# A change to a kernel

A Trainium2 kernel in Tile. Each change is traced through the code before it is run; then its result is given, and at the end why.

## The inputs

From the reference program:

~~~python
D_MODEL = 1024
BATCH = 1
SEQ = 2048
DEPTH = 1
GRID_W = 64
ATTN_HEADS = 8
HEAD_DIM = 64
ATTN_WIDTH = ATTN_HEADS * HEAD_DIM
WIN_ROWS = 8
WIN_COLS = 16
Q_COLS = 16
BAND_COLS = 2 * WIN_COLS
CONV_WIDTH = D_MODEL - ATTN_WIDTH
CONV_K = 31
IN_WIDTH = 3 * ATTN_WIDTH + 2 * CONV_WIDTH
N_EXPERTS = 16
EC_CAPACITY_FACTOR = 2
EXPERT_FF = 2048
NORM_EPS = 1e-6
kernel_name = "hybrid_natten_conformer_ec_moe_encoder"
_drawn_inputs = setup_inputs
def setup_inputs(seed: int = 0) -> dict:
    key = jax.random.key(seed)
    ks = jax.random.split(key, 20)
    f32 = jnp.float32
    nrm = lambda k, shape, scale: jax.random.normal(k, shape, f32) * scale
    gain = lambda k, shape: 1.0 + 0.02 * jax.random.normal(k, shape, f32)
    return {
        "x": jax.random.normal(ks[0], (BATCH, SEQ, D_MODEL), f32),
        "norm1_g": gain(ks[1], (DEPTH, D_MODEL)),
        "w_in": nrm(ks[2], (DEPTH, D_MODEL, IN_WIDTH), D_MODEL ** -0.5),
        "rpb": nrm(ks[3], (DEPTH, ATTN_HEADS, 2 * WIN_ROWS - 1, 2 * WIN_COLS - 1), 0.02),
        "conv_w": nrm(ks[4], (DEPTH, CONV_K, CONV_WIDTH), CONV_K ** -0.5),
        "conv_b": nrm(ks[5], (DEPTH, CONV_WIDTH), 0.02),
        "conv_ln_g": gain(ks[6], (DEPTH, CONV_WIDTH)),
        "conv_ln_b": nrm(ks[7], (DEPTH, CONV_WIDTH), 0.02),
        "attn_out_g": gain(ks[8], (DEPTH, ATTN_WIDTH)),
        "conv_out_g": gain(ks[9], (DEPTH, CONV_WIDTH)),
        "w_out": nrm(ks[10], (DEPTH, D_MODEL, D_MODEL), (2 * DEPTH * D_MODEL) ** -0.5),
        "norm2_g": gain(ks[11], (DEPTH, D_MODEL)),
        "w_router": nrm(ks[12], (DEPTH, D_MODEL, N_EXPERTS), D_MODEL ** -0.5),
        "w_gate": nrm(ks[13], (DEPTH, N_EXPERTS, D_MODEL, EXPERT_FF), D_MODEL ** -0.5),
        "w_up": nrm(ks[14], (DEPTH, N_EXPERTS, D_MODEL, EXPERT_FF), D_MODEL ** -0.5),
        "w_down": nrm(ks[15], (DEPTH, N_EXPERTS, EXPERT_FF, D_MODEL), (2 * DEPTH * EXPERT_FF) ** -0.5),
        "final_g": gain(ks[16], (D_MODEL,)),
    }
def setup_inputs(seed=0):
    import zlib
    import numpy as np
    out = dict(_drawn_inputs(seed))
    spreads = {}
    factors = {'norm1_g': 2.822,
     'rpb': 5.79,
     'conv_b': 3.305,
     'conv_ln_g': 4.918,
     'conv_ln_b': 5.644,
     'attn_out_g': 5.829,
     'conv_out_g': 5.747,
     'norm2_g': 5.831,
     'final_g': 2.859}
    for name, (base, spread) in spreads.items():
        noise = np.random.default_rng([zlib.crc32(name.encode()), seed]).standard_normal(out[name].shape)
        drawn = base * np.exp(spread * noise) if base else spread * noise
        out[name] = __import__('jax').numpy.asarray(drawn.astype(out[name].dtype))
    for name, factor in factors.items():
        out[name] = (out[name] * factor).astype(out[name].dtype)
    return out
~~~

## The kernel

This version passes the check below. Parts that the changes do not touch are left out, as marked.

~~~python
from contextlib import ExitStack
import concourse.bass as bass
import concourse.tile as tile
from concourse import mybir
from concourse.masks import make_identity
from concourse._compat import with_exitstack
F32 = mybir.dt.float32
F32R = mybir.dt.float32r
BF16 = mybir.dt.bfloat16
I32 = mybir.dt.int32
AF = mybir.ActivationFunctionType
ALU = mybir.AluOpType
AX = mybir.AxisListType
P = 128
T = 2048
D = 1024
H = 8
E = 16
FF = 2048
CAP = 256
EPS = 1e-6
NEG = -1.0e30
# ... lines 23 to 36 stand in the diff
PV_N = 144
C_ONES, C_TRI, C_IOTA, C_BASE, C_AUX = 0, 128, 256, 512, 528
C_N = 528 + 32
@with_exitstack
def kernel_body(
    ctx: ExitStack,
    tc: tile.TileContext,
    x: bass.AP,
    xT: bass.AP,
    w_in: bass.AP,
    tb: bass.AP,
    pv: bass.AP,
    rows: bass.AP,
# ... lines 50 to 56 left out
):
    nc = tc.nc
    ctx.enter_context(tc.manual_schedule())
    const = ctx.enter_context(tc.tile_pool(name="const", bufs=1))
    dram = ctx.enter_context(tc.tile_pool(name="dram", bufs=1, space=bass.MemoryType.DRAM))
# ... lines 62 to 64 left out
    big = ctx.enter_context(tc.tile_pool(name="big", bufs=N_SLOTS))
# ... lines 66 to 69 left out
    def slot(shape, dt=F32):
        return big.tile(shape, dt, tag="s", name=uid("s"))
    def e2(shape, dt=F32):
        return sm.tile(shape, dt, tag="e2", name=uid("e"))
    def col(n=1, dt=F32, tag="c"):
        return tiny.tile([P, n], dt, tag=f"{tag}{n}", name=uid("c"))
    def bank(shape, dt=F32):
        return psum.tile(shape, dt, tag="b", name=uid("b"))
    pe = [None]
    def mm(o, l, r, start, stop):
        pe[0] = nc.tensor.matmul(o, l, r, start=start, stop=stop)
    def tr(o, i, idt):
        pe[0] = nc.tensor.transpose(o, i, idt)
    def load(dst, src):
        i = nc.sync.dma_start(dst, src)
        tc.add_manual_dep(
            i.ins, pe[0].ins.name, mybir.DependencyInfo(mybir.DependencyClass.Sync, mybir.DependencyReason.DATA),
            reason="load order",
        )
    def mm3(o, lh, ll, rh, rl, start, stop):
        mm(o, lh, rh, start, False)
        mm(o, lh, rl, False, False)
        mm(o, ll, rh, False, stop)
    def split(hi, lo, src):
        nc.scalar.activation(hi, src, AF.Copy)
        nc.vector.tensor_tensor(lo, src, hi.bitcast(F32), op=ALU.subtract)
    ident = const.tile([P, P], F32, name="ident")
    make_identity(nc, ident)
    pv_sb = const.tile([P, PV_N], F32, tag="pv", name="pv_sb")
# ... lines 99 to 117 stand in the diff
    h2_scr = dram.tile([T, D], F32, name="h2_scr")
    hT = []
    def load_xT(c):
        ts_ = []
        for dh in range(2):
            t = slot([P, 4, 512])
            nc.sync.dma_start(
                t, xT[dh * 512 : (dh + 1) * 512, c * 512 : (c + 1) * 512].rearrange("(a p) t -> p a t", p=P)
            )
            ts_.append(t)
        return ts_
    def load_x(c):
        ts_ = []
        for hf in range(2):
            t = slot([P, 2, D])
            r0 = c * 512 + hf * 256
            nc.sync.dma_start(t, x[r0 : r0 + 256, :].rearrange("(a p) d -> p a d", p=P))
            ts_.append(t)
        return ts_
    def norm_scale(xs):
        ms = col(4, tag="ms")
        for j in range(4):
            t = xs[j // 2][:, j % 2, :]
            nc.scalar.activation(t, t, AF.Square, accum_out=ms[:, j : j + 1])
        return rsqrt_mean(ms, D, 4)
    def spread(r):
        rb = bank([P, 512])
        for j in range(4):
            tr(rb[:, j * P : (j + 1) * P], r[:, j : j + 1].to_broadcast([P, P]), ident)
        return rb
    def norm_apply(c, xt, rb):
        parts = [(slot([P, 4, 512], F32R), slot([P, 4, 512], F32R)) for _ in xt]
        def rest(k):
            dh, bs = k // 2, slice(2 * (k % 2), 2 * (k % 2) + 2)
            hi, lo = parts[dh]
            eng = nc.gpsimd if k == POOL_LO and c else nc.vector
            eng.tensor_tensor(out=lo[:, bs], in0=xt[dh][:, bs], in1=hi[:, bs].bitcast(F32), op=ALU.subtract)
        for k in range(4):
            dh, b = divmod(k, 2)
            v = xt[dh]
            for a in range(2 * b, 2 * b + 2):
                g = pv_sb[:, PV_G1 + dh * 4 + a : PV_G1 + dh * 4 + a + 1]
                nc.vector.scalar_tensor_tensor(v[:, a, :], v[:, a, :], g, rb, op0=ALU.mult, op1=ALU.mult)
            bs = slice(2 * b, 2 * b + 2)
            nc.scalar.activation(parts[dh][0][:, bs], v[:, bs], AF.Copy)
            if k:
                rest(k - 1)
        rest(3)
        hT.append(parts)
    def load_w(*cols):
        raw = const.tile([P, 8, 256], F32, tag="ab", name=uid("raw"))
        n = 256 // len(cols)
        for s, f0 in enumerate(cols):
# ... lines 171 to 174 left out
    def split_w(raw, s, eng=None):
        w = slot([P, 2, 8, P], F32R)
        v = raw[:, :, s * P : (s + 1) * P]
        nc.scalar.activation(w[:, 0], v, AF.Copy)
        (eng or nc.gpsimd).tensor_tensor(out=w[:, 1], in0=v, in1=w[:, 0].bitcast(F32), op=ALU.subtract)
        return w
    def proj(ps, w, c, permute=False):
        for d in range(8):
# ... lines 183 to 186 left out
            mm3(ps, w[:, 0, d, :], w[:, 1, d, :], rh, rl, d == 0, d == 7)
    fill, later = [], []
    now, credit = [0], [0.0]
    def pump(t):
        now[0] += t
        credit[0] += t
        while fill and credit[0] >= fill[0][0]:
            cost, f = fill.pop(0)
# ... lines 195 to 198 left out
        while later and later[0][0] <= now[0]:
            later.pop(0)[1]()
    def conv_block(i, u):
        a = slot([P, T])
        tap_w = lambda k: pv_sb[:, PV_CW + i * 31 + k : PV_CW + i * 31 + k + 1]
        def first():
            nc.vector.tensor_scalar(
                a, u, tap_w(15), pv_sb[:, PV_CB + i : PV_CB + i + 1], op0=ALU.mult, op1=ALU.add
            )
        def tap(k):
            sh = k - 15
            s, e = max(0, -sh), T - max(0, sh)
            nc.vector.scalar_tensor_tensor(
                a[:, s:e], u[:, s + sh : e + sh], tap_w(k), a[:, s:e], op0=ALU.mult, op1=ALU.add
            )
        def to_tokens(b):
            ps = bank([P, 4, P])
            for j in range(4):
                tr(ps[:, j, :], a[:, (b * 4 + j) * P : (b * 4 + j + 1) * P], ident)
            st = e2([P, 4, P])
            nc.scalar.activation(st, ps, AF.Copy)
            nc.scalar.dma_start(dw_scr[b, :, :, i * P : (i + 1) * P], st)
# ... lines 221 to 223 left out
        return [(1.3, first)] + [(2.3, lambda k=k: tap(k)) for k in range(31) if k != 15] + [(0, finish)]
    def a_or_g(w, c):
        ps = bank([P, 512])
        proj(ps, w, c)
        return ps
    def gate_a(i, u, wa, wg, c, between=None):
        pg = a_or_g(wg, c)
        sg = e2([P, 512])
# ... lines 232 to 235 left out
        nc.vector.tensor_tensor(u[:, c * 512 : (c + 1) * 512], pa, sg, op=ALU.mult)
    def q_part(b, w, c):
        ps = bank([P, 512])
        proj(ps, w, c, permute=True)
        hi, lo = e2([P, 512], F32R), e2([P, 512], F32R)
        nc.scalar.activation(hi, ps, AF.Copy, scale=0.125)
        nc.vector.scalar_tensor_tensor(lo, ps, 0.125, hi.bitcast(F32), op0=ALU.mult, op1=ALU.subtract)
        cs = slice(c * 512, (c + 1) * 512)
        nc.sync.dma_start(qh_scr[b * P : (b + 1) * P, cs].bitcast(F32), hi.bitcast(F32))
        nc.sync.dma_start(ql_scr[b * P : (b + 1) * P, cs].bitcast(F32), lo.bitcast(F32))
    def k_part(b, w, c):
        ps = bank([P, 512])
        proj(ps, w, c)
        hi, lo = e2([P, 512], F32R), e2([P, 512], F32R)
        split(hi, lo, ps)
        cs = slice(c * 512, (c + 1) * 512)
        nc.sync.dma_start(kh_scr[b * P : (b + 1) * P, cs].bitcast(F32), hi.bitcast(F32))
        nc.sync.dma_start(kl_scr[b * P : (b + 1) * P, cs].bitcast(F32), lo.bitcast(F32))
    def v_part(hh, wh, wl, t):
        c, j = divmod(t, 4)
        ps = bank([P, 256])
        for d in range(8):
# ... lines 258 to 271 stand in the diff
        for scr, o in ((qh_scr, (h % 2) * 64), (ql_scr, (1 - h % 2) * 64)):
# ... lines 273 to 279 stand in the diff
            load(kl.bitcast(F32), kl_scr[h * 64 : (h + 2) * 64, :].bitcast(F32))
# ... lines 281 to 296 stand in the diff
        kind, i = jobs[n]
        if kind == "a":
            raws[n] = load_w(2048 + i * P, 1536 + i * P)
        elif kind == "v":
            raws[n] = load_w(1024 + i * 256)
        elif i % 2 == 0:
            raws[n] = raws[n + 1] = load_w(512 * (kind == "k") + i * P)
    def prepare(n):
        kind, i = jobs[n]
        raw = raws.pop(n)
        if kind == "v":
            wh, wl = slot([P, 8, 256], F32R), slot([P, 8, 256], F32R)
            nc.scalar.activation(wh, raw, AF.Copy)
            nc.gpsimd.tensor_tensor(out=wl, in0=raw, in1=wh.bitcast(F32), op=ALU.subtract)
            ws[n] = (wh, wl)
# ... lines 312 to 327 left out
    u = slot([P, T])
# ... lines 329 to 341 left out
    for n, (kind, i) in enumerate(jobs):
        if n + 1 < len(jobs):
            fetch(n + 1)
        w = ws.pop(n)
        if kind == "a":
            u = slot([P, T])
        for c in range(4):
            if c == 2 and n + 1 < len(jobs):
                prepare(n + 1)
            if kind == "a":
                gate_a(i, u, w[1], w[0], c)
                pump(9.4)
            elif kind == "v":
                if i == 1 and c == 3:
                    break
                for t in range(4):
                    v_part(i, *w, c * 4 + t)
                    pump(2.5)
                if i == 1:
                    if c == 0:
# ... lines 362 to 375 stand in the diff
        ymv[c] = col(8, tag="mv")
        load(ys[c], dw_scr[c])
    def conv_stats(c, t):
        bst = col(6, tag="bs")
        nc.vector.bn_stats(bst, ys[c][:, t])
        nc.vector.bn_aggr(ymv[c][:, 2 * t : 2 * t + 2], bst)
    def conv_rstd(c):
        ymv[c, "r"] = rsqrt_mean(ymv[c].rearrange("p (r k) -> p r k", k=2)[:, :, 1], 1.0, 4)
    def conv_norm(c, t):
        y = ys[c][:, t]
        nc.vector.tensor_scalar(
            y, y, ymv[c][:, 2 * t : 2 * t + 1], ymv[c, "r"][:, t : t + 1], op0=ALU.subtract, op1=ALU.mult
        )
        nc.gpsimd.tensor_tensor(out=y, in0=y, in1=ln_gb[:, 0], op=ALU.mult)
        nc.gpsimd.tensor_tensor(out=y, in0=y, in1=ln_gb[:, 1], op=ALU.add)
    def conv_store(c):
        nc.gpsimd.dma_start(y_scr[c], ys[c])
    def wo_load(b):
        raw = slot([P, 2, D])
        load(raw, w_out[b * 256 : (b + 1) * 256, :].rearrange("(e p) f -> p e f", p=P))
        wo[b] = [None, None, raw]
    def wo_lead(b, s, k):
        if wo[b][0] is None:
            wo[b][0:2] = slot([P, 2, D], F32R), slot([P, 2, D], F32R)
        hi, lo, raw = (v[:, s, k * 512 : (k + 1) * 512] for v in wo[b])
        nc.gpsimd.tensor_scalar(hi, raw, pv_sb[:, PV_OG + b * 2 + s : PV_OG + b * 2 + s + 1], None, op0=ALU.mult)
    def wo_rest(b, s, k):
# ... lines 403 to 421 stand in the diff
        khv = kh.rearrange("p (r c) -> p r c", c=64)[:, r0 : r0 + nr, c0 : c0 + ncol]
# ... lines 423 to 488 stand in the diff
    def stage_y(t):
        ym[t] = e2([P, 512])
        nc.sync.dma_start(ym[t], y_scr[t // 4, :, t % 4])
    def stage_z(t):
        nc.scalar.activation(ym[t], ym[t], AF.Silu)
# ... lines 494 to 510 stand in the diff
            m = slot([P, 2, 2, 4, P], F32R)
            mc[t], mc[t + 1] = m[:, 0], m[:, 1]
        m = mc[t]
        ps = bank([P, 4, P])
# ... lines 515 to 531 stand in the diff
            r2s[t] = rsqrt_mean(ss[:, 0:1], D)
    def stage_h(t):
        xt = xm[t]
        nc.sync.dma_start(acc[t * P : (t + 1) * P, :], xt[:, 0])
        nc.vector.scalar_tensor_tensor(xt[:, 1], xt[:, 0], r2s.pop(t), g2, op0=ALU.mult, op1=ALU.mult)
        nc.sync.dma_start(h2_scr[t * P : (t + 1) * P, :], xt[:, 1])
    def stage_d(t):
        xt = xm.pop(t)
        if t % 2 == 0:
            hts[t] = slot([P, 2, 8, P])
            hts[t + 1] = hts[t][:, 1]
            hts[t] = hts[t][:, 0]
        ht = hts[t]
        for b in range(2):
            ps = bank([P, 4, P])
            for j in range(4):
                tr(ps[:, j, :], xt[:, 1, (b * 4 + j) * P : (b * 4 + j + 1) * P], ident)
            if b == 0:
                nc.scalar.activation(ht[:, 0:4], ps, AF.Copy)
            else:
                nc.vector.tensor_copy(ht[:, 4:8], ps)
    def stage_r(t):
        ht = hts.pop(t)
        lg = bank([P, E])
        for d in range(8):
            mm(lg, ht[:, d], wr[:, d, :], d == 0, d == 7)
        mx = col()
        nc.vector.tensor_reduce(mx, lg, axis=AX.X, op=ALU.max)
        ex = col(E, tag="ex")
        nc.vector.tensor_scalar(ex, lg, mx, None, op0=ALU.subtract)
        nc.gpsimd.tensor_tensor(out=ex, in0=euler, in1=ex, op=ALU.pow)
        exs[t] = ex
    def stage_s(t):
        ex = exs.pop(t)
        sx = col()
        nc.vector.tensor_reduce(sx, ex, axis=AX.X, op=ALU.add)
        rx = col()
        nc.vector.reciprocal(rx, sx)
        nc.vector.tensor_scalar(aff[:, t, :], ex, rx, None, op0=ALU.mult)
    row0, rk, wins = [], [], {}
    def stage_k(t):
        if t == 0:
            row0.append(slot([P, 16, P]))
            rk.append(bank([P, 16]))
            mm(rk[0], ones16, zero16, True, False)
        a = aff[:, t, 0:1]
        ps = bank([P, P])
        tr(ps, a.to_broadcast([P, P]), ident)
        row = row0[0][:, t]
        nc.scalar.activation(row, ps, AF.Copy)
        w = []
        for k in range((t + 7) // 8):
            n = min(8, t - 8 * k)
            g = e2([P, 8, P], BF16)
            nc.vector.tensor_scalar(
                g[:, :n], row0[0][:, 8 * k : 8 * k + n], a, None, op0=ALU.is_lt, op1=ALU.add,
                accum_out=cnt[:, t, k : k + 1],
            )
            w += [g[:, j] for j in range(n)]
        eq, g = e2([P, P]), e2([P, P], BF16)
        nc.vector.scalar_tensor_tensor(eq, row, a, tri, op0=ALU.is_equal, op1=ALU.mult)
        nc.vector.scalar_tensor_tensor(g, row, a, eq, op0=ALU.is_lt, op1=ALU.add)
        wins[t] = w + [g]
    def stage_l(t):
# ... lines 596 to 602 stand in the diff
    for c in range(4):
        o = 12 * c
        on(o, lambda c=c: conv_load(c))
        for t in range(4):
            on(o + 7 + t, lambda c=c, t=t: conv_stats(c, t))
            on(o + 12 + t, lambda c=c, t=t: conv_norm(c, t))
        on(o + 10, lambda c=c: conv_rstd(c))
        on(o + 16, lambda c=c: conv_store(c))
    for b in range(4):
        on((58, 66, 90, 106)[b], lambda b=b: wo_load(b))
        for n in range(4):
# ... lines 614 to 655 stand in the diff
    nc.vector.tensor_copy(small[:, 0 : 2 * P], cs_t[:, C_ONES : C_ONES + 2 * P])
    ones16, tri = small[:, 0:P], small[:, P : 2 * P]
    levels = const.tile([P, 15], I32, name="levels")
    nc.vector.tensor_copy(levels, cs_t[:, C_IOTA + 1 : C_IOTA + 16])
    zero16 = small[:, 2 * P : 2 * P + 16]
    nc.vector.memset(zero16, 0.0)
    cnt = const.tile([P, 16, 2], F32, name="cnt")
    nc.vector.memset(cnt, 0.0)
    def gate_parts(ts_, e0, g):
        rest = e2([P, 16, g])[:, ts_]
        av = aff[:, ts_, e0 : e0 + g]
        gv = [aux[:, ts_, e0 : e0 + g, 2 + k] for k in range(3)]
        nc.vector.tensor_copy(gv[0], av)
        nc.vector.tensor_tensor(rest, av, gv[0], op=ALU.subtract)
        nc.vector.tensor_copy(gv[1], rest)
        nc.vector.tensor_tensor(gv[2], rest, gv[1], op=ALU.subtract)
    def route(e0, g, bits):
        thr = const.tile([P, g], I32, name=uid("thr"))
# ... lines 674 to 677 left out
        def offer(b, nb):
# ... lines 679 to 682 left out
            nc.vector.tensor_tensor(
                cand, thr[:, :].unsqueeze(1).to_broadcast([P, k, g]), lv[:, :].unsqueeze(2).to_broadcast([P, k, g]),
                op=ALU.bitwise_or,
            )
            ge = e2([P, k, g, 16], BF16)
            nc.vector.tensor_tensor(
                ge, aff[:, :, e0 : e0 + g].rearrange("p t e -> p e t").unsqueeze(1).to_broadcast([P, k, g, 16]),
                cand.bitcast(F32).unsqueeze(3).to_broadcast([P, k, g, 16]), op=ALU.is_ge,
            )
            red = tiny.tile([P, k, g], BF16, tag=f"red{e0}", name=uid("rd"), bufs=2)
            with nc.allow_low_precision("counts up to 16"):
                nc.vector.tensor_reduce(red, ge, axis=AX.X, op=ALU.add)
            state["red"] = red
        def count(b, nb):
            tot = bank([P, (1 << nb) - 1, g])
            mm(tot, ones16, state["red"], True, True)
            state["tot"] = tot
        def take(b, nb):
# ... lines 701 to 704 left out
            with nc.allow_low_precision("counts up to 15"):
                nc.vector.tensor_reduce(keep, kf.rearrange("p k g -> p g k"), axis=AX.X, op=ALU.add)
# ... lines 707 to 709 left out
        while b:
            nb = min(bits, b)
            b -= nb
            def step(b=b, nb=nb, prev=prev):
                if prev is None:
# ... lines 715 to 721 left out
        def choose():
            take(*prev)
            sel = e2([P, 2, 17, g], BF16)
            state["sel"] = sel
            for k, op in ((0, ALU.is_gt), (1, ALU.is_equal)):
                nc.vector.tensor_tensor(
                    sel[:, k, 0:16], av, thr.bitcast(F32).unsqueeze(1).to_broadcast([P, 16, g]), op=op,
                )
            nc.vector.memset(sel[:, :, 16], 0.0)
        def before():
            sel = state["sel"]
            pre = bank([P, 2, 17, g])
            mm(pre, tri, sel, True, False)
            for t in range(16):
                mm(
                    pre[:, :, t + 1 : 17], ones16, sel[:, :, t].unsqueeze(2).to_broadcast([P, 2, 16 - t, g]),
# ... lines 738 to 740 left out
        def place():
# ... lines 742 to 744 left out
            pg, pe_, ke = e2([P, 16, g]), e2([P, 16, g]), e2([P, 16, g])
            nc.vector.scalar_tensor_tensor(pg, pre[:, 0, 0:16], -BIG, sel[:, 0, 0:16], op0=ALU.add, op1=ALU.mult)
            nc.vector.tensor_tensor(pe_, pre[:, 1, 0:16], ngt[:, :].unsqueeze(1).to_broadcast([P, 16, g]), op=ALU.add)
            nc.vector.scalar_tensor_tensor(ke, pe_, float(CAP), sel[:, 1, 0:16], op0=ALU.is_lt, op1=ALU.mult)
            nc.vector.scalar_tensor_tensor(pe_, pe_, -BIG, ke, op0=ALU.add, op1=ALU.mult)
            nc.vector.scalar_tensor_tensor(slots[:, :, e0 : e0 + g], pg, BIG, pe_, op0=ALU.add, op1=ALU.add)
            gate_parts(slice(0, 16), e0, g)
        return steps + [(choose, before), (place, lambda: None)]
    ids, gates, hot = {}, {}, {}
    def one_hot(e, ts_):
        if e not in hot:
            hot[e] = slot([P, 16, 256], BF16)
        for t in ts_:
            nc.vector.tensor_scalar(hot[e][:, t], iota, slots[:, t, e : e + 1], None, op0=ALU.is_equal)
    def make_list(e):
        oh = hot.pop(e)
        lp = bank([P, 2, 8])
        for hf in range(2):
            for t in range(16):
                mm(lp[:, hf, 0:5], oh[:, t, hf * P : (hf + 1) * P], aux[:, t, e, :], t == 0, t == 15)
        ls = col(12, tag="ls")
        l3 = ls.rearrange("p (h k) -> p h k", h=2)
        nc.vector.tensor_copy(l3[:, :, 0:5], lp[:, :, 0:5])
        idx = [col(1, I32, tag="idx") for _ in range(2)]
        for hf in range(2):
            nc.vector.scalar_tensor_tensor(
                idx[hf], l3[:, hf, 0:1], float(P), l3[:, hf, 1:2], op0=ALU.mult, op1=ALU.add
            )
        gt = col(2, tag="gt")
        nc.vector.tensor_tensor(gt, l3[:, :, 3], l3[:, :, 4], op=ALU.add)
        nc.vector.tensor_tensor(gt, gt, l3[:, :, 2], op=ALU.add)
        ids[e], gates[e] = idx, gt
    xs_raw, xsT = {}, {}
    def gather_rows(dst, src, idx):
        for hf in range(2):
            nc.gpsimd.indirect_dma_start(
                out=dst[:, hf, :], out_offset=None, in_=src,
                in_offset=bass.IndirectOffsetOnAxis(ap=idx[hf][:, :1], axis=0),
            )
    def gather(e):
        xs_raw[e] = slot([P, 2, D])
        gather_rows(xs_raw[e], h2_scr[:, :], ids[e])
    def turn(e, b):
        if b == 0:
            xsT[e] = (slot([P, 8, 256], F32R), slot([P, 8, 256], F32R))
        hi, lo = xsT[e]
        ps = bank([P, 2, 256])
        for hf in range(2):
            for j in range(2):
                d = b * 2 + j
                tr(ps[:, j, hf * P : (hf + 1) * P], xs_raw[e][:, hf, d * P : (d + 1) * P], ident)
        split(hi[:, b * 2 : b * 2 + 2], lo[:, b * 2 : b * 2 + 2], ps)
    raw_w, hl_w = {}, {}
    def load_part(u, part):
        e, k = divmod(u, 8)
        fs = slice(k * 256, (k + 1) * 256)
        if part < 2:
            raw = slot([P, 8, 256])
            load(raw, (w_gate, w_up)[part][e][:, fs].rearrange("(d p) f -> p d f", p=P))
        else:
            raw = slot([P, 2, D])
            load(raw, w_down[e][fs, :].rearrange("(c p) m -> p c m", p=P))
        raw_w[u, part] = raw
    def split_part(u, part, k):
        if k == 0:
            shape = [P, 8, 256] if part < 2 else [P, 2, D]
            hl_w[u, part] = (slot(shape, F32R), slot(shape, F32R))
        split(*(v.rearrange("p a b -> p (a b)")[:, k * 1024 : (k + 1) * 1024] for v in (*hl_w[u, part], raw_w[u, part])))
        if k == 1 and 0 < u < NU - 2:
            load_part(u + 2, part)
    hid = {}
    accs = {}
    def up_chunk(e, j):
        u = e * 8 + j // 2
        xh, xl = xsT[e]
        fs = slice((j % 2) * P, (j % 2 + 1) * P)
        ps = bank([P, 2, 256])
        for i in range(2):
            wh, wl = hl_w[u, i]
            for d in range(8):
                mm3(ps[:, i], wh[:, d, fs], wl[:, d, fs], xh[:, d], xl[:, d], d == 0, d == 7)
        return ps
    def act_chunk(e, j, ps):
        s = e2([P, 256])
        nc.scalar.activation(s, ps[:, 0], AF.Silu)
        nc.vector.tensor_tensor(s, s, ps[:, 1], op=ALU.mult)
        h = e2([P, 2, 256], F32R)
        split(h[:, 0], h[:, 1], s)
        hid[e, j] = h
    def down_chunk(e, j):
        if j == 0:
            accs[e] = [bank([P, 512]) for _ in range(4)]
        h = hid.pop((e, j))
        wh, wl = hl_w[e * 8 + j // 2, 2]
        for m in range(2):
            ms = slice(m * P, (m + 1) * P)
            for n in range(2):
                ns = slice(n * 512, (n + 1) * 512)
                mm3(
                    accs[e][m * 2 + n], h[:, 0, ms], h[:, 1, ms], wh[:, j % 2, ns], wl[:, j % 2, ns],
                    j == 0, j == 15,
                )
    def finish_expert(e):
        eo = slot([P, 2, D])
        for m in range(2):
            for n in range(2):
                dst = eo[:, m, n * 512 : (n + 1) * 512]
                g = gates[e][:, m : m + 1]
                if n == 0:
                    nc.scalar.activation(dst, accs[e][m * 2 + n], AF.Copy, scale=g)
                else:
                    nc.vector.tensor_scalar(dst, accs[e][m * 2 + n], g, None, op0=ALU.mult)
            nc.gpsimd.indirect_dma_start(
                out=acc[:, :], out_offset=bass.IndirectOffsetOnAxis(ap=ids[e][m][:, :1], axis=0),
                in_=eo[:, m, :], in_offset=None, compute_op=ALU.add,
# ... lines 860 to 866 stand in the diff
        if t + 3 < 16:
# ... lines 868 to 894 stand in the diff
            stage_k(t - 2)
        stage_c(t, 1)
        if t >= 1:
            stage_r(t - 1)
        if t >= 2:
            stage_l(t - 2)
        if t >= 11:
            load_part(*((0, 0), (0, 1), (0, 2), (1, 0), (1, 1))[t - 11])
    base = e2([P, 48])
    nc.sync.dma_start(base, cst[:, C_BASE : C_BASE + 48])
    load_part(1, 2)
    stage_h(15)
    tables = const.tile([P, 4 * D], BF16, tag="ab", name="tables")
    iota = tables[:, 0:256]
    aux = tables[:, 256 : 256 + 16 * E * 5].rearrange("p (t e k) -> p t e k", t=16, e=E)
    slots = tables[:, 256 + 16 * E * 5 : 256 + 16 * E * 7].bitcast(F32).rearrange("p (t e) -> p t e", e=E)
# ... lines 911 to 913 left out
    nc.vector.tensor_copy(
        aux[:, :, :, 0:2], base[:, 16:48].rearrange("p (t k) -> p t k", k=2).unsqueeze(2).to_broadcast([P, 16, E, 2]),
    )
    stage_k(14)
    gate_parts(slice(0, 15), 0, 1)
# ... lines 919 to 925 left out
    c0 = col(16, tag="ct")
    nc.vector.tensor_tensor(c0, cnt[:, :, 0], cnt[:, :, 1], op=ALU.add)
    nc.vector.tensor_tensor(c0, base[:, 0:16], c0, op=ALU.subtract)
    nc.vector.tensor_tensor(slots[:, :, 0], c0, rk[0], op=ALU.add)
    one_hot(0, range(16))
    gate_parts(slice(15, 16), 0, 1)
# ... lines 932 to 937 left out
    for part in range(3):
        load_part(2, part)
    todo, early = {}, {}
    def at(j, f, when=todo):
        when.setdefault(j, []).append(f)
    def steps_at(j, steps):
        for k, (f, g) in enumerate(steps):
            at(j + k, f)
            at(j + k + 1, g, early)
# ... lines 947 to 949 left out
    def final_load(t):
        y = slot([P, 2, D])
        nc.sync.dma_start(y[:, 0], acc[t * P : (t + 1) * P, :])
        fin[t] = y
    def final_norm(t):
        y = fin[t]
        ss = col(2, tag="ss")
        nc.scalar.activation(y[:, 1], y[:, 0], AF.Square, accum_out=ss[:, 0:1])
        fin[t, "r"] = rsqrt_mean(ss[:, 0:1], D)
    def final_store(t):
        y = fin.pop(t)
        nc.vector.scalar_tensor_tensor(y[:, 1], y[:, 0], fin.pop((t, "r")), last["fg"], op0=ALU.mult, op1=ALU.mult)
        nc.sync.dma_start(out[t * P : (t + 1) * P, :], y[:, 1])
    last = {}
    def last_begin():
        last["fg"] = slot([P, D])
        nc.sync.dma_start(last["fg"], rows[T : T + D].partition_broadcast(P))
        last["mine"] = slot([P, 2, D])
        gather_rows(last["mine"], acc[:, :], ids[E - 1])
    for e in range(1, E):
        j = (e - 1) * 16 + {1: 9, 2: 10}.get(e, 4)
        at(j, lambda e=e: one_hot(e, range(8)))
        at(j + 1, lambda e=e: one_hot(e, range(8, 16)))
        at(j + 2, lambda e=e: make_list(e))
        at(j + 2, lambda e=e: gather(e))
        for b in range(4):
            at(e * 16 - 2 + b // 2, lambda e=e, b=b: turn(e, b))
    at((E - 1) * 16 + 1, last_begin)
    for t in range(16):
        j = (E - 1) * 16 + 2 + t * 3 // 4
        at(j, lambda t=t: final_load(t))
        at(j + 1, lambda t=t: final_norm(t))
        at(j + 2, lambda t=t: final_store(t))
    for jj in range(E * 16 + 1):
        e, j = divmod(jj, 16)
        u = jj // 2
        ps = up_chunk(e, j) if e < E else None
        for f in early.pop(jj, []):
# ... lines 988 to 990 left out
        if jj:
            down_chunk(*divmod(jj - 1, 16))
# ... lines 993 to 996 left out
        for f in todo.pop(jj, []):
# ... lines 998 to 1002 left out
    mine, fg = last["mine"], last["fg"]
    res = slot([P, 2, D])
    for m in range(2):
        ss = col(2, tag="fs")
        for n in range(2):
            ns = slice(n * 512, (n + 1) * 512)
            nc.vector.scalar_tensor_tensor(
                mine[:, m, ns], accs[e][m * 2 + n], gates[e][:, m : m + 1], mine[:, m, ns], op0=ALU.mult, op1=ALU.add
# ... lines 1011 to 1021 left out
def _bias_index():
# ... lines 1023 to 1026 left out
    for cv, ncol in enumerate(CV_COLS):
        cb, c0 = ((0, 0), (1, 8), (3, 40))[cv]
        off = TB_OFF[cv]
        for rv, nr in enumerate(RV_ROWS):
            rg, r0 = ((0, 0), (1, 4), (3, 20))[rv]
            q_r, q_c = (rg * 8 + qr)[:, None, None], (cb * 16 + qc)[:, None, None]
            k_r, k_c = (r0 + np.arange(nr))[None, :, None], (c0 + np.arange(ncol))[None, None, :]
            rs = np.clip(q_r - 4, 0, 24)
            cs = np.clip(q_c - 8, 0, 48)
            ok = (k_r >= rs) & (k_r < rs + 8) & (k_c >= cs) & (k_c < cs + 16)
            at = (k_r - q_r + 7) * 31 + (k_c - q_c + 15)
# ... lines 1038 to 1100 left out
~~~

## The check

Each version is built for the chip and then run in the instruction-level simulator with its race detector on. The run must end, and the outputs must be finite and agree with the reference within bounds. A version can fail by a data race, a semaphore race, a deadlock, NaN or inf, wrong values, a read of memory that it has not written, or a refusal by the build. The simulator fills memory that was never written with NaN and refuses most reads of bytes that still belong to an earlier tile. Tile gives a tile its slot at its first write; tiles of one tag take their slots in the order in which the code first writes them, while other ready work may be reordered; a deadlock over slots is found when the kernel is built.

## Change 1, to the kernel above

~~~diff
--- before.py
+++ after.py
@@ -23,14 +23,14 @@
 BIG = 1024.0
 EULER = 2.718281828459045
 N_SLOTS = 22
-PT_DVE = 2
-PT_END = 116
+NORM_POOL = 2
 POOL_LO = 1
 LAG = 9
 RG = [(0, 0, 12), (1, 4, 16), (1, 12, 16), (2, 20, 12)]
 RV_ROWS = [12, 16, 12]
 CB = [(0, 0, 24), (1, 8, 32), (1, 24, 32), (2, 40, 24)]
 CV_COLS = [24, 32, 24]
+CBO = [0, 3, 1, 2]
 TB_OFF = [0, 1920, 960]
 TB_W = 3200
 PV_G1, PV_CW, PV_CB, PV_OG = 0, 8, 132, 136
@@ -99,19 +99,22 @@
     nc.sync.dma_start(pv_sb, pv)
     nhalf = const.tile([P, 8], F32, name="nhalf")
     nc.gpsimd.memset(nhalf, -0.5)
+    one = const.tile([P, 1], F32, name="one")
+    nc.gpsimd.memset(one, 1.0)
     euler = const.tile([P, E], F32, name="euler")
     nc.gpsimd.memset(euler, EULER)
-    def rsqrt_mean(ss, n, k=1):
+    def rsqrt_mean(ss, n, k=1, r=None):
         a = col(k)
         nc.vector.tensor_scalar(a, ss, 1.0 / n, EPS, op0=ALU.mult, op1=ALU.add)
-        r = col(k)
+        if r is None:
+            r = col(k)
         nc.gpsimd.tensor_tensor(out=r, in0=a, in1=nhalf[:, :k], op=ALU.pow)
         return r
     qh_scr = dram.tile([H * 64, T], F32R, name="qh_scr")
     ql_scr = dram.tile([H * 64, T], F32R, name="ql_scr")
     kh_scr = dram.tile([H * 64, T], F32R, name="kh_scr")
     kl_scr = dram.tile([H * 64, T], F32R, name="kl_scr")
-    v_scr = dram.tile([H, 4, 64, 8, 64], F32, name="v_scr")
+    v_scr = dram.tile([H, 4, 64, 8, P], F32R, name="v_scr")
     dw_scr = dram.tile([4, P, 4, 512], F32, name="dw_scr")
     y_scr = dram.tile([4, P, 4, 512], F32, name="y_scr")
     acc = dram.tile([T, D], F32, name="acc")
@@ -258,14 +261,16 @@
             lh = hT[c][d // 4][0][:, d % 4, j * P : (j + 1) * P]
             ll = hT[c][d // 4][1][:, d % 4, j * P : (j + 1) * P]
             mm3(ps, lh, ll, wh[:, d, :], wl[:, d, :], d == 0, d == 7)
-        st = e2([P, 4, 64])
-        nc.scalar.activation(st, ps.rearrange("p (h d) -> p h d", h=4), AF.Copy)
+        st = e2([P, 4, P], F32R)
+        parts = st.rearrange("p (a b) (k d) -> p a (b k) d", b=2, k=2)
+        split(parts[:, :, 0::3], parts[:, :, 1:3], ps.rearrange("p (a b d) -> p a b d", a=2, b=2))
         r0 = 2 * (t % 2)
         nc.scalar.dma_start(
-            v_scr[hh * 4 : (hh + 1) * 4, r0 : r0 + 2, :, t // 2, :].rearrange("h r c d -> (r c) h d"), st
+            v_scr[hh * 4 : (hh + 1) * 4, r0 : r0 + 2, :, t // 2, :].rearrange("h r c d -> (r c) h d").bitcast(F32),
+            st.bitcast(F32),
         )
     heads = {}
-    tbs = {}
+    tbs, vts = {}, {}
     def load_qk(h):
         qt = slot([P, T], F32R)
         hs = slice(h * 64, (h + 1) * 64)
@@ -273,7 +278,7 @@
             load(qt[o : o + 64].bitcast(F32), scr[hs].bitcast(F32))
         kh = slot([P, T], F32R)
         load(kh.bitcast(F32), kh_scr[hs].bitcast(F32).unsqueeze(0).to_broadcast([2, 64, T]))
-        heads[h] = [qt, kh, None, None]
+        heads[h] = [qt, kh, None]
     def load_kl(h):
         if h % 2 == 0:
             kl = slot([P, T], F32R)
@@ -281,16 +286,17 @@
         else:
             kl = heads[h - 1][2]
         heads[h][2] = kl
-    def load_v(h):
-        vt = slot([P, 32, 64])
-        for cb, (_, c0, ncol) in enumerate(CB):
-            load(vt[: 4 * ncol, cb * 8 : cb * 8 + 8, :], v_scr[h, :, c0 : c0 + ncol])
-        heads[h][3] = vt
-    def load_tb(h):
-        for k, (o, w) in enumerate(((0, TB_OFF[1]), (TB_OFF[1], TB_W - TB_OFF[1]))):
-            t = slot([P, w])
-            load(t, tb[h, :, o : o + w])
-            tbs[h, k] = t
+    def load_v(h, k):
+        vt = slot([P, 2, 8, P], F32R)
+        for j, cb in enumerate(CBO[2 * k : 2 * k + 2]):
+            _, c0, ncol = CB[cb]
+            load(vt[: 4 * ncol, j].bitcast(F32), v_scr[h, :, c0 : c0 + ncol].bitcast(F32))
+            vts[h, cb] = vt[:, j]
+    def load_tb(h, k):
+        o, w = ((0, TB_OFF[1]), (TB_OFF[1], TB_W - TB_OFF[1]))[k]
+        t = slot([P, w])
+        load(t, tb[h, :, o : o + w])
+        tbs[h, k] = t
     jobs = [("q", 1), ("a", 1), ("q", 2), ("q", 3), ("a", 2), ("k", 0), ("k", 1), ("a", 3), ("k", 2), ("k", 3), ("v", 0), ("v", 1)]
     ws, raws = {}, {}
     def fetch(n):
@@ -362,14 +368,15 @@
                         load_qk(0)
                         load_kl(0)
                     elif c == 1:
-                        load_tb(0)
-                        load_v(0)
+                        load_tb(0, 0)
+                        load_tb(0, 1)
+                        load_v(0, 0)
             else:
                 (q_part if kind == "q" else k_part)(i, w[0], c)
                 pump(4.4)
         if kind == "a":
             fill += conv_block(i, u)
-    attn = [slot([P, 4, 512]) for _ in range(4)]
+    attn = [slot([P, T]) for _ in range(4)]
     ys, ymv, wo = {}, {}, {}
     def conv_load(c):
         ys[c] = slot([P, 4, 512])
@@ -403,19 +410,18 @@
         hi, lo, raw = (v[:, s, k * 512 : (k + 1) * 512] for v in wo[b])
         g = pv_sb[:, PV_OG + b * 2 + s : PV_OG + b * 2 + s + 1]
         nc.vector.scalar_tensor_tensor(lo, raw, g, hi.bitcast(F32), op0=ALU.mult, op1=ALU.subtract)
-    tiles = [(h, rg, cb) for h in range(H) for rg in range(4) for cb in range(4)]
-    st_p, st_pt, sums, outs = {}, {}, {}, {}
-    asq, ara = {}, {}
+    tiles = [(h, cb, rg) for h in range(H) for cb in CBO for rg in range(4)]
+    st_p, st_ps, pts, sums, outs = {}, {}, {}, {}, {}
     def scores(i):
-        h, rg, cb = tiles[i]
+        h, cb, rg = tiles[i]
         cv, c0, ncol = CB[cb]
         rv, r0, nr = RG[rg]
-        if cb == 0:
-            sums[h, rg] = (col(4, tag="nm"), col(4, tag="rs"))
+        if rg == 0:
+            sums[h, cb] = (col(4, tag="nm"), col(4, tag="rs"))
         bt = tbs[h, cv % 2]
         boff = TB_OFF[cv] % TB_OFF[1] + sum(RV_ROWS[:rv]) * ncol
         n = nr * ncol
-        qt, kh, kl, vt = heads[h]
+        qt, kh, kl = heads[h]
         off = (h % 2) * 64
         qs = slice((rg * 4 + cb) * P, (rg * 4 + cb + 1) * P)
         ps = bank([P, 512])
@@ -423,66 +429,79 @@
         klv = kl.rearrange("p (r c) -> p r c", c=64)[off : off + 64, r0 : r0 + nr, c0 : c0 + ncol]
         mm(ps[:, :n], qt[:, qs], khv, True, False)
         mm(ps[:, :n], qt[off : off + 64, qs], klv, False, True)
-        nm, rs_ = sums[h, rg]
+        nm, rs_ = sums[h, cb]
         s = e2([P, 512])
         nc.vector.tensor_tensor_reduce(
             out=s[:, :n], in0=ps[:, :n], in1=bt[:, boff : boff + n], scale=-1.0, scalar=3.0e38,
-            op0=ALU.add, op1=ALU.min, accum_out=nm[:, cb : cb + 1],
+            op0=ALU.add, op1=ALU.min, accum_out=nm[:, rg : rg + 1],
         )
         nc.scalar.activation(
-            s[:, :n], s[:, :n], AF.Exp, bias=nm[:, cb : cb + 1], scale=-1.0, accum_out=rs_[:, cb : cb + 1]
+            s[:, :n], s[:, :n], AF.Exp, bias=nm[:, rg : rg + 1], scale=-1.0, accum_out=rs_[:, rg : rg + 1]
         )
         st_p[i] = s
+    def normed(i):
+        h, cb, rg = tiles[i]
+        n = RG[rg][2] * CB[cb][2]
+        s, rs_ = st_p[i], sums[h, cb][1]
+        ri = col(1, tag="ri")
+        nc.vector.reciprocal(ri, rs_[:, rg : rg + 1])
+        eng = nc.gpsimd if i % NORM_POOL else nc.vector
+        eng.tensor_scalar(s[:, :n], s[:, :n], ri, None, op0=ALU.mult)
+    def places(v, rg):
+        if rg == 0:
+            return v[:, 0:5:2].unsqueeze(1)
+        if rg == 3:
+            return v[:, 11:16:2].unsqueeze(1)
+        return v[:, 3 + (rg - 1) * 4 : 9 + (rg - 1) * 4].rearrange("p (a b) q -> p a b q", a=2)[:, :, 0::2]
     def transposes(i):
-        h, rg, cb = tiles[i]
+        h, cb, rg = tiles[i]
         nk = 4 * CB[cb][2]
         nch = RG[rg][2] // 4
         s = st_p.pop(i)
-        ps = bank([P, 512])
+        ps = bank([P, 4, P])
         for c in range(nch):
-            tr(ps[:nk, c * P : (c + 1) * P], s[:, c * nk : (c + 1) * nk], ident)
-        pt = e2([P, 512])
-        if i % 5 < PT_DVE or i >= PT_END:
-            nc.vector.tensor_copy(pt[:nk, : nch * P], ps[:nk, : nch * P])
-        else:
-            nc.scalar.activation(pt[:nk, : nch * P], ps[:nk, : nch * P], AF.Copy)
-        st_pt[i] = pt
+            tr(ps[:nk, c], s[:, c * nk : (c + 1) * nk], ident)
+        if rg == 0:
+            pts[h, cb] = (slot([P, 16, P], F32R), slot([P, 16, P], F32R))
+        hi, lo = (places(v[:nk], rg) for v in pts[h, cb])
+        src = ps[:nk, :nch].rearrange("p (a b) q -> p a b q", b=nch // hi.shape[1])
+        nc.scalar.activation(hi, src, AF.Copy)
+        st_ps[i] = (hi, lo, src)
+    def rests(i):
+        hi, lo, src = st_ps.pop(i)
+        nc.vector.tensor_tensor(lo, src, hi.bitcast(F32), op=ALU.subtract)
     def values(i):
-        h, rg, cb = tiles[i]
+        h, cb, k = tiles[i]
         nk = 4 * CB[cb][2]
-        rc0, nch = RG[rg][1] // 4, RG[rg][2] // 4
-        pt = st_pt.pop(i)
-        vt = heads[h][3]
-        if cb == 0:
-            outs[h, rg] = bank([P, 4, 64])
-        o = outs[h, rg]
-        for c in range(nch):
-            mm(
-                o[:, cb], pt[:nk, c * P : (c + 1) * P], vt[:nk, cb * 8 + rc0 + c, :], c == 0, c == nch - 1,
-            )
-        if cb == 3:
-            ri = col(4, tag="ri")
-            nc.vector.reciprocal(ri, sums[h, rg][1])
-            nc.vector.tensor_tensor(
-                attn[rg][:, :, h * 64 : (h + 1) * 64], o, ri[:, :].unsqueeze(2).to_broadcast([P, 4, 64]), op=ALU.mult
-            )
-    def attn_sumsq(rg, cb):
-        if cb == 0:
-            asq[rg] = col(4, tag="as")
-        junk = e2([P, 512])
-        nc.scalar.activation(junk, attn[rg][:, cb], AF.Square, accum_out=asq[rg][:, cb : cb + 1])
-    def attn_rms(rg):
-        ara[rg] = rsqrt_mean(asq[rg], 512, 4)
-    def attn_scale(rg, cb):
-        eng = nc.gpsimd if rg < 1 else nc.vector
-        eng.tensor_scalar(attn[rg][:, cb], attn[rg][:, cb], ara[rg][:, cb : cb + 1], None, op0=ALU.mult)
+        if k == 0:
+            outs[h, cb] = bank([P, 4, P])
+        o, vt = outs[h, cb], vts[h, cb]
+        for g in ((0, 1, 2), (3, 4), (5, 6), (7,))[k]:
+            r0, nr = ((0, 1), (0, 2), (0, 2), (1, 2), (1, 2), (2, 2), (2, 2), (3, 1))[g]
+            at = 15 if g == 7 else 2 * g
+            for p, part in enumerate(pts[h, cb]):
+                nc_mm = nc.tensor.matmul(
+                    o[:, r0 : r0 + nr], vt[:nk, g], part[:nk, at : at + nr],
+                    start=g == 0 and p == 0, stop=g == 7 and p == 1, skip_group_check=True,
+                )
+                pe[0] = nc_mm
+        if k == 3:
+            del pts[h, cb]
+            a = (h % 2) * 64
+            mine, rest = slice(a, a + 64), slice(64 - a, 128 - a)
+            t = e2([P, 4, P])
+            nc.scalar.activation(t[mine], o[rest], AF.Copy)
+            dst = attn[h // 2][mine].rearrange("p (r b c) -> p r b c", b=4, c=16)[:, :, cb]
+            ov, tv = (v[mine].rearrange("p g (r c) -> p (g r) c", c=16) for v in (outs.pop((h, cb)), t))
+            nc.vector.tensor_tensor(dst, ov, tv, op=ALU.add)
     gains = const.tile([P, 2 * D], F32, tag="ab", name="gains")
     nc.scalar.dma_start(gains, rows[0:2048].partition_broadcast(P))
     ln_gb, g2 = gains[:, 0:D].rearrange("p (a d) -> p a d", a=2), gains[:, D : 2 * D]
     wr = const.tile([P, 8, E], F32, name="wr")
     nc.scalar.dma_start(wr, w_router.rearrange("p (d e) -> p d e", d=8))
     aff = const.tile([P, 16, E], F32, name="aff")
-    ma, mc, ym, yr, xm, hts, r2s, exs = {}, {}, {}, {}, {}, {}, {}, {}
+    ranorm, rcnorm = (const.tile([P, 16], F32, name=n) for n in ("ranorm", "rcnorm"))
+    ma, mc, ym, yr, xm, hts, r2s, exs, ara = {}, {}, {}, {}, {}, {}, {}, {}, {}
     def stage_x(t):
         xm[t] = slot([P, 2, D])
         nc.sync.dma_start(xm[t][:, 0], x[t * P : (t + 1) * P, :])
@@ -494,17 +513,23 @@
         junk = e2([P, 512])
         ss = col(2, tag="ys")
         nc.scalar.activation(junk, ym[t], AF.Square, accum_out=ss[:, 0:1])
-        yr[t] = rsqrt_mean(ss[:, 0:1], 512)
-    def stage_w(t):
-        nc.vector.tensor_scalar(ym[t], ym[t], yr.pop(t), None, op0=ALU.mult)
-    def stage_a(rg, cb):
-        if cb == 0:
-            ma[rg] = (slot([P, 4, 512], F32R), slot([P, 4, 512], F32R))
-        ps = bank([P, 4, P])
-        for j in range(4):
-            tr(ps[:, j, :], attn[rg][:, cb, j * P : (j + 1) * P], ident)
-        hi, lo = (v.rearrange("p j (r k c) -> p j r k c", r=8, k=4)[:, :, :, cb] for v in ma[rg])
-        split(hi, lo, ps.rearrange("p j (r c) -> p j r c", r=8))
+        yr[t] = rsqrt_mean(ss[:, 0:1], 512, r=rcnorm[:, t : t + 1])
+    def stage_a(u):
+        ts_ = slice(u * 256, (u + 1) * 256)
+        m = slot([P, 2, 4, 256], F32R)
+        for b in range(4):
+            nc.scalar.activation(m[:, 0, b], attn[b][:, ts_], AF.Copy)
+            nc.vector.tensor_tensor(m[:, 1, b], attn[b][:, ts_], m[:, 0, b].bitcast(F32), op=ALU.subtract)
+        for t in range(2):
+            ma[2 * u + t] = m[:, :, :, t * P : (t + 1) * P]
+    def stage_q(t):
+        sq = e2([P, 4, P])
+        for b in range(4):
+            nc.scalar.activation(sq[:, b], attn[b][:, t * P : (t + 1) * P], AF.Square)
+        ps = bank([P, 2])
+        for b in range(4):
+            mm(ps[:, 0:1], sq[:, b], one, b == 0, b == 3)
+        ara[t] = rsqrt_mean(ps[:, 0:1], 512, r=ranorm[:, t : t + 1])
     def stage_b(t):
         y = ym.pop(t)
         if t % 2 == 0:
@@ -515,17 +540,19 @@
         for j in range(4):
             tr(ps[:, j, :], y[:, j * P : (j + 1) * P], ident)
         split(m[:, 0], m[:, 1], ps)
-    def stage_c(t, n, halfway=None):
-        mh, ml = ma[t // 4]
-        ts_, ns = slice((t % 4) * P, (t % 4 + 1) * P), slice(n * 512, (n + 1) * 512)
-        ps = bank([P, 512])
-        for e in range(8):
-            if e == 4 and halfway:
-                halfway()
-            wh, wl = wo[e // 2][0:2]
-            lh, ll = (mh[:, e, ts_], ml[:, e, ts_]) if e < 4 else (mc[t][:, 0, e - 4], mc[t][:, 1, e - 4])
-            mm3(ps, lh, ll, wh[:, e % 2, ns], wl[:, e % 2, ns], e == 0, e == 7)
-        nc.vector.tensor_tensor(xm[t][:, 0, ns], ps, xm[t][:, 0, ns], op=ALU.add)
+    def stage_c(t, n, first=0):
+        ns = slice(n * 512, (n + 1) * 512)
+        for part in range(2):
+            ps = bank([P, 512])
+            for e in range(4):
+                wh, wl = wo[(0 if part else 2) + e // 2][0:2]
+                lh, ll = (v[:, k, e] for v in ((ma if part else mc)[t],) for k in range(2))
+                mm3(ps, lh, ll, wh[:, e % 2, ns], wl[:, e % 2, ns], e == 0, e == 3)
+            if part == 0 and n == 0:
+                stage_q(t)
+            nc.vector.scalar_tensor_tensor(
+                xm[t][:, 0, ns], ps, (ara if part else yr)[t], xm[t][:, 0, ns], op0=ALU.mult, op1=ALU.add
+            )
         if n:
             ss = col(2, tag="ss")
             nc.scalar.activation(xm[t][:, 1], xm[t][:, 0], AF.Square, accum_out=ss[:, 0:1])
@@ -596,7 +623,7 @@
         for j, g in enumerate(wins.pop(t)):
             mm(rk[0][:, j : j + 1], g, ones16[:, 0:1], False, j == t == 15)
     NT_ = len(tiles)
-    LS, LT = 4, 2
+    LS, LT = 6, 2
     beside = {}
     def on(i, *fs):
         beside.setdefault(i, []).extend(fs)
@@ -614,42 +641,45 @@
             i = (68, 76, 98, 114)[b] + (2 * n if b < 3 else n)
             on(i, lambda b=b, n=n: wo_lead(b, n // 2, n % 2))
             on(i + 2, lambda b=b, n=n: wo_rest(b, n // 2, n % 2))
-    for cb in range(4):
-        on(116 + cb, lambda cb=cb: attn_sumsq(0, cb))
-        on(120 + cb, lambda cb=cb: attn_scale(0, cb))
-        on(123 + cb, lambda cb=cb: stage_a(0, cb))
-    on(119, lambda: attn_rms(0))
     on(112, lambda: stage_y(0), lambda: stage_y(1))
-    on(114, lambda: stage_x(0))
-    on(116, lambda: stage_x(1))
+    on(119, lambda: stage_x(0))
+    on(121, lambda: stage_x(1))
     on(120, lambda: stage_y(2))
     on(124, lambda: stage_z(0))
     on(125, lambda: stage_z(1))
-    on(126, lambda: stage_w(0))
-    on(127, lambda: stage_w(1))
+    on(127, lambda: stage_b(0))
     for i in range(-LS, NT_):
-        if i < 0:
+        if -4 <= i < 0:
             v_part(1, *w, 16 + i)
             pump(100)
-        if i + LS < NT_:
-            h, rg, cb = tiles[i + LS]
-            k = rg * 4 + cb
+        if 0 <= i + LT < NT_:
+            transposes(i + LT)
+        j = i + LS
+        if j < NT_:
+            h, k = divmod(j, 16)
+            if k == 3:
+                load_v(h, 1)
             if h + 1 < H:
-                if k == 1:
-                    load_tb(h + 1)
                 if k == 3:
                     load_qk(h + 1)
                 if k == 5:
                     load_kl(h + 1)
-                if k == 7:
-                    load_v(h + 1)
-            scores(i + LS)
+                if k == 8:
+                    load_tb(h + 1, 0)
+                if k == 13:
+                    load_v(h + 1, 0)
+            if h and k == 0:
+                load_tb(h, 1)
+            scores(j)
+        if 0 <= j - 1 < NT_:
+            normed(j - 1)
         if 0 <= i + LT < NT_:
-            transposes(i + LT)
+            rests(i + LT)
         if i >= 0:
             values(i)
         for f in beside.pop(i, []):
             f()
+    stage_a(0)
     cs_t = e2([P, 512])
     nc.sync.dma_start(cs_t, cst[:, 0:512])
     small = const.tile([P, 2 * PV_N], BF16, tag="pv", name="small")
@@ -860,7 +890,6 @@
             )
     NU = E * 8
     order = [(p_, k) for p_ in range(3) for k in range(2)]
-    stage_c(0, 0, lambda: stage_b(0))
     for t in range(0, 16):
         if t + 2 < 16:
             stage_x(t + 2)
@@ -868,27 +897,15 @@
             stage_y(t + 3)
         if t + 1 < 16:
             stage_b(t + 1)
-        rg, tt = t // 4 + 1, t % 4
-        if rg < 4:
-            for cb in ((), (0,), (1,), (2, 3))[tt]:
-                stage_a(rg, cb)
-            if tt == 0:
-                for cb in range(4):
-                    attn_sumsq(rg, cb)
-                attn_rms(rg)
+        if t % 2 == 1 and t < 15:
+            stage_a((t + 1) // 2)
         if t >= 1:
             stage_h(t - 1)
         if t + 2 < 16:
             stage_z(t + 2)
         if t >= 2:
             stage_s(t - 2)
-        if t:
-            stage_c(t, 0)
-        if t + 2 < 16:
-            stage_w(t + 2)
-        if rg < 4:
-            for cb in ((0,), (1,), (2, 3), ())[tt]:
-                attn_scale(rg, cb)
+        stage_c(t, 0)
         if t >= 1:
             stage_d(t - 1)
         if t >= 2:
~~~

### Trace

1. Hunks in order.
   - Constants: `NORM_POOL`, `CBO` added, `PT_*` removed.
   - Const tile `one` [P,1]; `rsqrt_mean` takes a destination `r`; `v_scr` becomes F32R with 128-wide rows.
   - `v_part` stores hi and lo halves, tag "e2", [P,4,128].
   - `load_v(h,k)` loads two [P,2,8,P] slots per head; `load_tb(h,k)` loads one slot per call.
   - `attn` becomes four [P,T] slots, channel-major.
   - Tile order is now (h, cb, rg). `normed`, `places` and `rests` are new; `pts` is two slots per (h,cb); `values` builds a whole-bank [P,4,P] group.
   - `ranorm` and `rcnorm` are const tiles; `stage_a(u)` takes one slot per two token tiles; `stage_q` is new; `stage_c` has two groups with scaled adds.
   - `LS` is 6; the loop order and the `on` places move; the final 16-trip loop calls `stage_a` at odd t below 15.

2. `v_part`. `parts` has 64-wide positions (b k) = 0..3. The hi write `0::3` fills 0 and 3, and the lo write `1:3` fills 1 and 2. Even heads therefore hold hi,lo and odd heads lo,hi. All 128 columns are written before the store. `values` adds the two 64-partition halves, so their order does not matter.

3. Does `places` line up with `values`? rg0 gives 0,2,4; rg1 takes offsets 0 and 2 of each triple in 3..8: 3,5,6,8; rg2 gives 7,9,10,12; rg3 gives 11,13,15. Reads are g0 at 0, g1 at 2–3, g2 at 4–5, up to g6 at 12–13 and g7 at 15. Positions 1 and 14 are neither written nor read. `values(i)` with k=0 needs rg1, which is tile i+1, and `rests(i + LT)` has already reached i+2.

4. Accumulation in `o`. Only g=0, p=0 has `start`. The Trainium skill's PSUM page says this clears bits over the whole bank, and a later matmul without it overwrites where the bit is clear and adds where it is set. g=1 adds to block 0 and opens block 1, so the sums are right. One group owns the bank.

5. Tail of `values`. ACT copies `o[rest]` to `t[mine]`; DVE adds `ov` (PSUM) and `tv` (SBUF), so only one input is PSUM. `dst` is [64,32,16], as are `ov` and `tv`. Head 0 writes partitions 0–63 and head 1 writes 64–127 of `attn[0]`, so all rows are filled after eight heads.

6. Norms. `stage_c` part 0 uses `yr[t]`, set by `stage_z(t)` at 124, 125 or two trips ahead. Part 1 uses `ara[t]`, set by `stage_q(t)` inside `stage_c(t,0)`. Row scaling commutes with the product, and the dropped `stage_w` is replaced by the scalar. The e2 buffer count is in a left-out line, so that total cannot be formed.

7. Slots of tag "s" during attention, `N_SLOTS = 22`. At i=102: wo 4 plus raw, hi, lo of b=2 make 7; attn 4; two qt, two kh, one kl; v 2; tb 2; `pts` of the current cb 2. That is 22, and `transposes(104)` wants a new pair. Is this circular? ACT waits, then DVE waits at `rests(104)`. PE still runs `scores(108)`, `values(102)`, `transposes(105)` (its s was normed at i=100), `scores(109)` and `values(103)`, whose inputs were finished by `rests(103)` at i=101. That frees two `pts` slots and a v slot, so it only stalls.
   i=118 is alike: wo 9, attn 4, q/k 3, v 2, tb 1, pts 2 make 21, the new pair is one too many, and `values(119)` on PE frees it.

8. Slots in the final loop. Previously each `attn[rg]` ended when `stage_a(rg, ...)` finished. Now `stage_q(t)` reads all four up to t=15, so four slots stay for the whole loop. wo holds 8 (hi and lo of four blocks), `row0` holds 1.
   At t=3: 8 + 4 + 1, xm 2..5 is 4, mc 2, ma 2 make 21; `hts` at `stage_d(2)` makes 22, which fits. In the old order t=3 also reached 22, so the bookkeeping agrees with a passing kernel.

9. t=11 and t=12. At t=11: 21 before `stage_d(10)`, then `hts` makes 22. The trip then frees xm[10], mc(10,11) and ma(10,11), leaving 19; `load_part(0,0)` makes 20. At t=12: xm[14] makes 21; xm[11] and the `hts` pair go, leaving 19; `load_part(0,1)` makes 20. The loaded parts are not split inside this loop.

10. t=13. `stage_x(15)` makes 21: wo 8, attn 4, row0 1, xm 12–15, mc(12,13), ma(12,13), two loaded parts. `stage_b(14)` takes a new mc pair: 22. `stage_a(7)` then runs `m = slot([P, 2, 4, 256], F32R)` and first writes it with `nc.scalar.activation(m[:, 0, b], attn[b][:, ts_], AF.Copy)`. This is the 23rd live tile.

11. Can any of the 22 end without that write? xm[12] ends at `stage_d(12)`, whose transposes read `xt[:, 1]` written by `stage_h(12)` on DVE. That instruction stands behind `stage_a(7)`'s DVE subtracts, which need the blocked ACT copy. The PE path also passes `stage_c(13, 0)`, where `stage_q(13)` needs ACT squares queued behind the same copy. mc(12,13) and ma(12,13) end only after `stage_c(13, 1)`. wo, attn, row0, xm 13–15, mc(14,15) and the loaded parts all end later still. Unlike step 7, no engine can run past the block to one of these releases.

12. Could reordering rescue it? If ready DVE, ACT and PE work were moved ahead, `stage_h(12)` and `stage_d(12)` could free xm[12]. The kernel opens `tc.manual_schedule()`, which points to the written order on each engine, and under that order the cycle is closed. The exact latitude of that mode is not printed and remains the doubt.

13. Weighing: layout, accumulation and scalars check out, and no unordered access was found. The forecast is a slot deadlock at t=13: attn's four slots now outlive the point where two weight parts are prefetched, giving 23 tiles for 22 slots, with the release behind the waiting write. The build should report it.

Verdict before the run: it deadlocks (chance of passing: 13 in 100).

### Result

The version deadlocked.

~~~text
DeadlockException: Deadlock detected!
Tile s1506_8351 (needed by I-8352, InstActivation from kernel.py::521) is waiting for a slot of tag 's' of pool 'big' (bufs=22); all of that tag's slots are held by s1085_6224, s1086_6225, s1201_6794, s1415_7884, s1442_8029, s1444_8033, s1446_8041, s1473_8188, s1474_8190, s1502_8339, s1503_8341, s1504_8343, s325_3270, s326_3271, s327_3272, s328_3273, s805_5158, s806_5159, s853_5345, s854_5346, s989_5856, s990_5857.
If the tiles on a line above must be live at the same time, raise bufs= for their tag or give some of them another tag.
  line 1114, in kernel: with _tile.TileContext(nc) as tc:
~~~

## Trying a fix

Steps 10 and 11 found it. Tile s1506_8351 is `m` of `stage_a(7)`. The holders include s1473_8188 and s1502_8339, loaded at t=11 and t=12. An odd trip up to 13 peaks at 22 without loads, counting `hts`, so both must wait.

~~~diff
--- before.py
+++ after.py
@@ -916,6 +916,7 @@
         if t >= 2:
             stage_l(t - 2)
-        if t >= 11:
-            load_part(*((0, 0), (0, 1), (0, 2), (1, 0), (1, 1))[t - 11])
+        if t >= 13:
+            for unit_part in (((0, 0), (0, 1)), ((0, 2), (1, 0)), ((1, 1),))[t - 13]:
+                load_part(*unit_part)
     base = e2([P, 48])
     nc.sync.dma_start(base, cst[:, C_BASE : C_BASE + 48])
~~~

Trip 13 now peaks at 22 at `stage_d(12)` and ends at 19; two loads make 21. Trip 14 takes no other slot, ends at 19 and reaches 21 after its two loads. Trip 15 reaches 22 with `hts`, then falls. The five loads keep their order. The count is tight but closed on printed lines. What remains is a fault behind the build stop, in the left-out e2 count or in numerical results. Chance of passing: 77 in 100.

The patched version passed the check.

The run confirms that holding back the first two loads closes the deadlock; the patched version was not run on a chip. "An odd trip up to 13 peaks at 22" fails at t=1, where `row0` does not exist yet and the peak is 21. "Trip 15 reaches 22 with `hts`" is false too: `stage_q(15)` ends the four `attn` tiles before `stage_d(14)` first writes `hts`, so that trip peaks at its opening 21 and `hts` makes 18. "Both must wait" is stronger than the count shows: one load fewer admits `m`, and the slot that `hts` then needs is `xm[12]`'s, which the transposes of `stage_d(12)` free without waiting for `hts`; that variant was not run and rests on the unseen bank count. The patch cures the fault, but three loads now start later: the first two, and `(0, 2)`, which moves from t=13 to t=14. `stage_a` at the odd trip's end is another place, not run.

## Why change 1 failed

A tile takes its slot at its first write, and tiles of one tag are first written in code order, as the check's statement says. A full tag is harmless only if some release can be reached without the write that waits. Before the change each `attn[rg]` ended with its last `stage_a(rg, ...)`, so its slot was free again before the weight parts were prefetched.

On a chip. The build stops while the instructions are being ordered, so no program exists and nothing reaches a chip.

The trace in hindsight. Steps 10 and 11 decided it, and both hold. A full tag of 22 slots always prints 22 holders, so their number alone shows little; read in creation order, their names fit step 10's list, the two loaded parts included, which supports step 9's count. Step 12 was left open on what `manual_schedule()` allows; the result settles that no reordering rescued this point. Step 7's stalls at i=102 and i=118 rested on unseen bank counts, and the build did get past them to t=13. The patched version then passed the whole check, which bears out the layout and accumulation of steps 2 to 6.

To carry over. When a change makes a group of slots live through a whole loop, recount the live tiles of that tag at each first write, late prefetches included, and check that the next release can be reached without the write that waits.
